# A change to a kernel

A Trainium2 kernel in Tile. Each change is traced through the code before it is run; then its result is given, and at the end why.

## The inputs

From the reference program:

~~~python
D_MODEL = 1024
BATCH = 1
SEQ = 1024
DEPTH = 1
N_META = 16
D_CONV = D_MODEL
CONV_WIDTH = 31
HG_HEADS = 8
HG_DK = 128
HG_DV = D_MODEL // HG_HEADS
D_HK = HG_HEADS * HG_DK
D_HV = HG_HEADS * HG_DV
CHUNK = 64
EPS = 1e-6
SPLIT_SIZES = (D_CONV, D_CONV, D_CONV, D_HK, D_HK, D_HV, D_HV, D_MODEL, D_MODEL)
D_IN = D_CONV * 3 + D_HK * 2 + D_HV * 2 + D_MODEL * 2
kernel_name = "hybrid_conformer_hgrn2_gated_block"
_first_inputs = setup_inputs
_narrow_inputs = setup_inputs
_drawn_inputs = setup_inputs
def setup_inputs(seed: int = 0) -> dict:
    key = jax.random.key(seed)
    ks = jax.random.split(key, 16)
    f32 = jnp.float32
    nrm = lambda k, shape, s: jax.random.normal(k, shape, f32) * s
    return {
        "x": nrm(ks[0], (BATCH, SEQ, D_MODEL), 1.0),
        "meta_tokens": nrm(ks[1], (N_META, D_MODEL), 1.0),
        "norm_g": 1.0 + nrm(ks[2], (DEPTH, D_MODEL), 0.02),
        "w_in": nrm(ks[3], (DEPTH, D_MODEL, D_IN), D_MODEL ** -0.5),
        "conv_w": nrm(ks[4], (DEPTH, CONV_WIDTH, D_CONV), CONV_WIDTH ** -0.5),
        "conv_b": nrm(ks[5], (DEPTH, D_CONV), 0.02),
        "ln_g": 1.0 + nrm(ks[6], (DEPTH, D_CONV), 0.02),
        "ln_b": nrm(ks[7], (DEPTH, D_CONV), 0.02),
        "w_conv_out": nrm(ks[8], (DEPTH, D_CONV, D_MODEL), D_CONV ** -0.5),
        "lb_logits": nrm(ks[9], (DEPTH + 1, D_HK), 0.5),
        "gnorm_g": 1.0 + nrm(ks[10], (DEPTH, D_HV), 0.02),
        "w_rec_out": nrm(ks[11], (DEPTH, D_HV, D_MODEL), D_HV ** -0.5),
        "w_out": nrm(ks[12], (DEPTH, D_MODEL, D_MODEL), D_MODEL ** -0.5),
        "final_g": 1.0 + nrm(ks[13], (D_MODEL,), 0.02),
    }
def setup_inputs(seed=0):
    import zlib
    import numpy as np
    out = dict(_first_inputs(seed))
    spreads = {}
    factors = {'norm_g': 5.198,
     'conv_b': 7.996,
     'ln_g': 8.0,
     'ln_b': 8.0,
     'lb_logits': 3.279,
     'gnorm_g': 8.0,
     'final_g': 2.742}
    for name, (base, spread) in spreads.items():
        noise = np.random.default_rng([zlib.crc32(name.encode()), seed]).standard_normal(out[name].shape)
        drawn = base * np.exp(spread * noise) if base else spread * noise
        out[name] = __import__('jax').numpy.asarray(drawn.astype(out[name].dtype))
    for name, factor in factors.items():
        out[name] = (out[name] * factor).astype(out[name].dtype)
    return out
def setup_inputs(seed=0):
    out = dict(_narrow_inputs(seed))
    wider = {'ln_g': 5.31, 'ln_b': 5.58, 'gnorm_g': 4.03, 'final_g': 3.09}
    for name, times in wider.items():
        mean = out[name].mean()
        out[name] = (mean + times * (out[name] - mean)).astype(out[name].dtype)
    return out
def setup_inputs(seed=0):
    import zlib
    import numpy as np
    out = dict(_drawn_inputs(seed))
    spreads = {}
    factors = {}
    for name, (base, spread) in spreads.items():
        noise = np.random.default_rng([zlib.crc32(name.encode()), seed]).standard_normal(out[name].shape)
        drawn = base * np.exp(spread * noise) if base else spread * noise
        out[name] = __import__('jax').numpy.asarray(drawn.astype(out[name].dtype))
    for name, factor in factors.items():
        out[name] = (out[name] * factor).astype(out[name].dtype)
    return out
~~~

## The kernel

This version passes the check below. Parts that the changes do not touch are left out, as marked.

~~~python
from contextlib import ExitStack
import concourse.bass as bass
import concourse.tile as tile
from concourse import mybir
from concourse.masks import make_identity
from concourse._compat import with_exitstack
F32 = mybir.dt.float32
F32R = mybir.dt.float32r
I32 = mybir.dt.int32
U8 = mybir.dt.uint8
AF = mybir.ActivationFunctionType
ALU = mybir.AluOpType
PSUM = bass.MemoryType.PSUM
P = 128
D = 1024
KT = 8
# ... lines 17 to 47 stand in the diff
    def hg_bank():
        return phg.tile([P, 512], F32, name="hg", tag="hg")
    ident = const.tile([P, P], F32, name="ident")
    make_identity(nc, ident)
    ones = const.tile([P, P], F32, name="ones")
    dve.memset(ones, 1.0)
    inv = const.tile([P, P], F32, name="inv")
    dve.memset(inv, 1.0 / D)
    mk = const.tile([P, 1152], U8, name="mk")
# ... lines 57 to 59 left out
    norm_g, conv_b, ln_g, ln_b, gnorm = (pt[:, i * KT:(i + 1) * KT] for i in range(5))
    lbl = pt[:, 5 * KT:7 * KT]
    cw = pt[:, 7 * KT:].rearrange("p (k t) -> p k t", t=TAPS)
# ... lines 63 to 87 left out
    marks = []
    early = []
    first_loads = []
    def gated(ins, mark):
        tc.add_manual_dep(ins.ins, mark.ins.name,
                          mybir.DependencyInfo(mybir.DependencyClass.NoSync, mybir.DependencyReason.DATA),
                          reason="prefetch distance")
# ... lines 95 to 98 left out
    def split(src, hi, lo):
        act.copy(out=hi, in_=src)
        dve.tensor_tensor(out=lo, in0=src, in1=hi.bitcast(F32), op=ALU.subtract)
    def split_dma(src, hi, lo):
        act.copy(out=hi, in_=src)
        act.activation(out=lo, in_=hi.bitcast(F32), func=AF.Copy, scale=-1.0)
        nc.gpsimd.dma_start(out=lo, in_=src, accum_op=ALU.add)
    def load_w(src, n=KT * P, chain=False, cuts=None, then=None):
        raw = wpool.tile([P, n], F32, name="wraw", tag="wraw", bufs=2)
        hi = wpool.tile([P, n], F32R, name="whi", tag="whi", bufs=3)
        lo = wpool.tile([P, n], F32R, name="wlo", tag="wlo", bufs=3)
        cuts = cuts or (0, n)
        for o0, o1 in zip(cuts, cuts[1:]):
            ld = nc.sync.dma_start(out=raw[:, o0:o1], in_=src[:, o0:o1])
            if chain or len(early) < 4:
                if not chain:
                    early.append(ld)
                in_order(ld)
            (split if chain else split_dma)(raw[:, o0:o1], hi[:, o0:o1], lo[:, o0:o1])
            if then is not None:
                then()
                then = None
        return hi, lo
    w_v0 = []
    xs, xhi, xlo = [], [], []
    s2 = slot("s2")
    def load_x(k):
        x = slot(f"x{k}")
        hi = slot(f"xhi{k}", dt=F32R)
        lo = slot(f"xlo{k}", dt=F32R)
# ... lines 129 to 135 stand in the diff
            act.activation(out=hi[:, p0:p1], in_=x[:, p0:p1], func=AF.Copy, scale=norm_g[:, k:k + 1])
            dve.scalar_tensor_tensor(out=lo[:, p0:p1], in0=x[:, p0:p1], scalar=norm_g[:, k:k + 1],
                                     in1=hi[:, p0:p1].bitcast(F32), op0=ALU.mult, op1=ALU.subtract)
    w_v0.append(load_w(wv[0, 0], chain=True, cuts=(0, 256, KT * P), then=lambda: load_x(0)))
    for k in range(KT):
# ... lines 141 to 146 left out
        else:
            sq = slot("sq")
            act.activation(out=sq, in_=xs[k], func=AF.Square)
            dve.tensor_tensor(out=s2, in0=s2, in1=sq, op=ALU.add)
    vmm = []
    def v_mm(ps, k, c, ws, hi, lo, pair, first, last, shared):
# ... lines 153 to 159 stand in the diff
            mm = pe.matmul(ps, lhsT=b, rhs=whi, start=False, stop=last, **kw)
        else:
            pe.matmul(ps[0:2 * NM], lhsT=pair[k], rhs=whi, start=first, stop=False, **kw)
            mm = pe.matmul(ps[0:NM], lhsT=hi[k][:, 0:NM], rhs=wlo, start=False, stop=last, **kw)
# ... lines 164 to 175 left out
        for c in range(9):
            ps = v0_banks[c // 2][:, (c % 2) * 256:(c % 2 + 1) * 256]
            v_mm(ps, k, c, w_v0, xhi, xlo, xpair, k == 0 and c % 2 == 0, k == KT - 1, True)
    ms = const.tile([P, 9], F32, name="ms")
# ... lines 180 to 186 stand in the diff
    dve.tensor_scalar(out=ms[:, 0:8], in0=pb[:, 0:8], scalar1=EPS, scalar2=None, op0=ALU.add)
    dve.tensor_scalar(out=ms[0:2 * NM, 8:9], in0=pb[0:2 * NM, 8:9], scalar1=EPS, scalar2=None, op0=ALU.add)
    rtok = const.tile([P, 9], F32, name="rtok")
    rsqrt(rtok, ms, 9, "x")
# ... lines 191 to 197 left out
    def bcast_tok(dg):
        res = []
# ... lines 200 to 204 left out
    unit = [0.0]
    def v_evac(q, c, ps, scaled):
        n = P if c < NC else 2 * NM
        for a in range(2):
            src = ps[0:n, a * P:(a + 1) * P]
            h = 2 * q + a
            dst = vt[h][:, c * P:(c + 1) * P] if c < NC else vm[:, h * P:(h + 1) * P]
# ... lines 212 to 229 left out
    v1 = v_quarter(1, w_v1, xhi, xlo, xpair, True)
    for _ in range(16):
        next(v1)
    rbc = slot("rbc")
    dgm = const.tile([NM, NM], F32, name="dgm")
    dve.tensor_scalar(out=dgm, in0=ident[0:NM, 0:NM], scalar1=rtok[0:NM, 8:9], scalar2=None, op0=ALU.mult)
    pb2 = hg_bank()
# ... lines 237 to 261 stand in the diff
    def score(K, Qv, s0, s1, w):
        ps = hg_bank()
        for c in range(NC):
            for i in range(4):
# ... lines 266 to 269 left out
    def put(dst, off, data):
        n = 1
        for d in dst.shape[1:]:
            n *= d
        m = mk[:, off:off + n]
        if len(dst.shape) == 4:
            m = m.rearrange("p (a b c) -> p a b c", b=dst.shape[2], c=dst.shape[3])
        elif len(dst.shape) == 3:
            m = m.rearrange("p (a b) -> p a b", b=dst.shape[2])
        dve.copy_predicated(out=dst, mask=m, data=data)
# ... lines 280 to 283 left out
        TT(out=SP[:, :, 1], in0=Pv[:, :, 2], in1=Pv[:, :, 3], op=ALU.mult)
        TT(out=SP[:, :, 0], in0=Pv[:, :, 1], in1=SP[:, :, 1], op=ALU.mult)
        TT(out=Pn, in0=Pv[:, :, 0], in1=SP[:, :, 0], op=ALU.mult)
    def hgrn(j, Fg, K, QD):
# ... lines 288 to 290 left out
        at = slot("attn", T).rearrange("p (c t) -> p c t", c=NC)
# ... lines 292 to 295 left out
        TT(out=QD[:, 2, :], in0=QD[:, 1, :], in1=F2[:, 1, :], op=M)
# ... lines 297 to 300 left out
        F8 = Fr.rearrange("p (b i1 i0 e) -> p e i0 i1 b", i1=2, i0=2, e=2)
        QD8 = QD.rearrange("p s (b i1 i0) -> p s i0 i1 b", i1=2, i0=2)
        for i0 in range(2):
            for e, s in ((0, 0), (1, 2)):
# ... lines 305 to 311 stand in the diff
        P2v = PA[:, 8:520].rearrange("p (b i) -> p i b", i=4)
        TT(out=QX4[:, 2:7:4], in0=QX4[:, 4:6], in1=P2v[:, 1:3].unsqueeze(3).broadcast_to([P, 2, 128, 2]), op=M)
        TT(out=QX4[:, 3], in0=QX4[:, 6], in1=P2v[:, 1].unsqueeze(2).broadcast_to([P, 128, 2]), op=M)
        adj = ad.rearrange("p c (j e) -> p c e j", e=2)
        put(adj, 0, p1[:, :, 0:32].rearrange("p c (e j) -> p c e j", e=2))
        put(adj[:, :, 1, :], 256, p1[:, :, 32:48])
# ... lines 318 to 323 stand in the diff
        P2t = P2v[:, 0].rearrange("p (b i) -> p i b", i=4)
        for i in range(4):
            TT(out=QYt[:, seg(i), 1:4], in0=QXt[:, 1:4, i],
# ... lines 327 to 334 left out
        TT(out=K8, in0=K8, in1=SP.unsqueeze(3).broadcast_to([P, 130, 3, 2]), op=M)
        P8v = P8[:, 2:130].rearrange("p (b i) -> p i b", i=4)
        TT(out=QY4[:, 2:7:4], in0=QY4[:, 4:6], in1=P8v[:, 1:3].unsqueeze(3).broadcast_to([P, 2, 32, 8]), op=M)
        TT(out=QY4[:, 3], in0=QY4[:, 6], in1=P8v[:, 1].unsqueeze(2).broadcast_to([P, 32, 8]), op=M)
        pv = p2.rearrange("p c (s b e) -> p s c b e", s=6, e=2)
        adv = ad.rearrange("p c (b i e) -> p i c b e", i=4, e=2)
        for g0, g1, i0, off in ((0, 3, 1, 384), (3, 5, 2, 576), (5, 6, 3, 704)):
# ... lines 342 to 348 left out
        TT(out=Qt[:, 1:4], in0=QY4[:, 1:4],
           in1=P8v[:, 0].unsqueeze(1).unsqueeze(3).broadcast_to([P, 3, 32, 8]), op=M)
# ... lines 351 to 355 left out
        TT(out=K32, in0=K32, in1=SP2.unsqueeze(3).broadcast_to([P, 32, 3, 8]), op=M)
        dve.tensor_scalar(out=K[:, 0:8], in0=K[:, 0:8], scalar1=P8[:, 1:2], scalar2=None, op0=M)
        for g0, g1, i0, off in ((0, 3, 1, 768), (3, 5, 2, 960), (5, 6, 3, 1088)):
# ... lines 359 to 395 left out
        for c in range(NC):
            dst = pk[c // 4][:, (c % 4) * P:(c % 4 + 1) * P]
# ... lines 398 to 401 left out
        act.copy(out=KTt[:, 0:512], in_=pk[0])
        act.copy(out=KTt[:, 512:896], in_=pk[1][:, 0:384])
        act.copy(out=KTt[0:2 * NM, 896:1024], in_=pk[1][0:2 * NM, 384:512])
# ... lines 405 to 408 left out
        for c in range(NC):
            dst = pd[c // 4][:, (c % 4) * P:(c % 4 + 1) * P]
# ... lines 411 to 413 left out
            else:
                pe.matmul(dst, lhsT=KTt[:, (c - 1) * P:c * P], rhs=vt[j][:, (c - 1) * P:c * P],
                          start=True, stop=True)
        act.copy(out=S[:, 0:P], in_=dS[0])
        for c in range(1, NC):
# ... lines 419 to 426 stand in the diff
            ps = hg_bank()
            po.append(ps)
            for c in range(4 * b, 4 * b + 4):
                dst = ps[:, (c % 4) * P:(c % 4 + 1) * P]
# ... lines 431 to 438 left out
        dve.tensor_scalar(out=mso, in0=ss, scalar1=1.0 / P, scalar2=EPS, op0=ALU.mult, op1=ALU.add)
        ro = small.tile([P, NC], F32, name="ro")
        rsqrt(ro, mso, NC, "o")
        for b in range(2):
# ... lines 443 to 450 stand in the diff
        for k in range(KT + 1):
            if k < KT:
                h = slot("h")
# ... lines 454 to 459 stand in the diff
            if k > 0:
# ... lines 461 to 471 stand in the diff
                    continue
                o, n, ps = blk
                fs = Fg[:, o:o + n]
                act.activation(out=fs, in_=ps[:, 0:n], func=AF.Sigmoid)
                dve.tensor_scalar(out=fs, in0=fs, scalar1=oml[:, j:j + 1], scalar2=lb[:, j:j + 1],
                                  op0=ALU.mult, op1=ALU.add)
                dve.tensor_scalar(out=K[:, o:o + n], in0=fs, scalar1=-1.0, scalar2=1.0,
                                  op0=ALU.mult, op1=ALU.add)
            head[j] = (Fg, K)
# ... lines 481 to 493 stand in the diff
                TT(out=qv, in0=psv, in1=qv, op=ALU.mult)
            bg.append(hgrn(j, *head.pop(j), QD))
        return run
    def v_job(q):
        def run(ws):
            if not hpair:
                hpair.extend(meta_pair(hh[k], hl[k], f"hpair{k}") for k in range(KT))
            yield from v_quarter(q, ws, hh, hl, hpair, False)
        return run
# ... lines 503 to 511 stand in the diff
                    continue
                o, n, ps = blk
                act.activation(out=sg[:, o:o + n], in_=ps[:, 0:n], func=AF.Sigmoid)
            glu[j] = sg
        return run
    def ga_job(j):
        def run(w):
            a = glu.pop(j)
            for blk in project(w, hh, hl, FB):
                yield
                if blk is None:
# ... lines 523 to 533 stand in the diff
            p0 = max(NM, d)
            dst = cj[:, p0 - NM:T]
            dve.scalar_tensor_tensor(out=dst, in0=a[:, p0 - d:L - d], scalar=cw[:, j, TAPS - 1 - d:TAPS - d],
                                     in1=dst, op0=ALU.mult, op1=ALU.add)
            yield
        if j == 0:
            cs = slot("csum", T)
            nc.gpsimd.tensor_copy(out=cs, in_=cj)
            csum.append(cs)
        else:
            TT(out=csum[0], in0=csum[0], in1=cj, op=ALU.add)
# ... lines 545 to 635 stand in the diff
        for b in range(2):
            ps = hg_bank()
            pe.matmul(ps, lhsT=inv, rhs=s[:, b * 512:(b + 1) * 512], start=True, stop=True)
# ... lines 639 to 651 left out
    def ln_var():
        vs = lnr.pop()
        pv = hg_bank()
        for c in range(NC):
            pe.matmul(pv[:, c:c + 1], lhsT=vs[:, c * P:(c + 1) * P], rhs=inv[:, 0:1], start=True, stop=True)
        mv = const.tile([P, NC], F32, name="mv")
        dve.tensor_scalar(out=mv, in0=pv[:, 0:NC], scalar1=EPS, scalar2=None, op0=ALU.add)
# ... lines 659 to 665 stand in the diff
        pr = lnr
        for j in range(KT):
            for b in range(2):
# ... lines 669 to 688 stand in the diff
                yield
# ... lines 690 to 802 stand in the diff
    xt, yj, fs = {}, {}, {}
    halves2 = (slice(0, 512), slice(512, 1024))
    def residual(ps, c, b, bs):
        TT(out=xt[c][:, bs], in0=xt[c][:, bs], in1=ps, op=ALU.add)
# ... lines 807 to 809 left out
    def finish(c):
        fm = small.tile([P, 1], F32, name="fm")
        TT(out=fm, in0=fs[c][:, 0:1], in1=fs[c][:, 1:2], op=ALU.add)
# ... lines 813 to 817 left out
        for b in range(2):
            bs = slice(b * 512, (b + 1) * 512)
# ... lines 820 to 825 left out
    for c in range(NC):
        xt[c] = slot("xt", D)
        gated(nc.gpsimd.dma_start(out=xt[c], in_=xtok[c * P:(c + 1) * P, :]), marks[-1])
# ... lines 829 to 843 left out
        pieces = halves2 if c < NC - 1 else (slice(0, 512), slice(512, 768), slice(768, 1024))
        for b, bs in enumerate(pieces):
# ... lines 846 to 851 left out
def block_masks():
# ... lines 853 to 859 left out
    parts = [(s == 2 * jj + e + c).transpose(0, 2, 1, 3, 4), (s == 2 * jj + c)]
# ... lines 861 to 867 left out
def kernel(x, meta_tokens, norm_g, w_in, conv_w, conv_b, ln_g, ln_b, w_conv_out,
# ... lines 869 to 872 left out
    A = lambda a: np.ascontiguousarray(np.asarray(a))
    x0 = A(x)[0]
    full = np.concatenate([A(meta_tokens), x0], axis=0)
    W = A(w_in)[0]
# ... lines 877 to 879 left out
    def col(v):
        return A(v).reshape(KT, P).T
    others = np.stack([tiles(W[:, s * D:(s + 1) * D]) for s in (0, 1, 2, 3, 4, 6, 7, 8)])
# ... lines 883 to 889 stand in the diff
        "wro": tiles(A(w_rec_out)[0]),
        "wco": tiles(A(w_conv_out)[0]),
        "wout": A(w_out)[0].reshape(KT, P, D),
# ... lines 893 to 910 left out
~~~

## The check

Each version is built for the chip and then run in the instruction-level simulator with its race detector on. The run must end, and the outputs must be finite and agree with the reference within bounds. A version can fail by a data race, a semaphore race, a deadlock, NaN or inf, wrong values, a read of memory that it has not written, or a refusal by the build. The simulator fills memory that was never written with NaN and refuses most reads of bytes that still belong to an earlier tile. Tile gives a tile its slot at its first write; tiles of one tag take their slots in the order in which the code first writes them, while other ready work may be reordered; a deadlock over slots is found when the kernel is built.

## Change 1, to the kernel above

~~~diff
--- before.py
+++ after.py
@@ -17,31 +17,40 @@
 T = 1024
 NM = 16
 L = T + NM
+LH = 528
+LX = 2 * LH
 NC = 8
 EPS = 1e-6
 TAPS = 31
 MAGIC = 1597463007.0
-FB = ((0, 348), (348, 346), (694, 346))
-RB = ((16, 512), (528, 512))
-SLOTS = 37
+FB = ((0, 264, 0), (264, 264, 264), (LH + NM, 256, LH), (LH + NM + 256, 256, LH + 256))
+RB = ((NM, 512, 0), (LH + NM, 512, 512))
+RB0 = ((0, 512, 0), (512, 512, 512))
+SLOTS = 35
 NSPILL = 6
-HG_GAP = 2.1
-CONV_RATE = 0.7
-GLU_OVER = 22
+HG_GAP = 1.85
+CONV_RATE = 0.57
+SUM_GAP = 3.6
+GLU_OVER = 15
 LN_AT = 3
+LOADS_AHEAD = 7
+SPLITS_AHEAD = 5
 @with_exitstack
 def hybrid_kernel(ctx: ExitStack, tc: tile.TileContext, xT, xtok, wv, wp, wro, wco, wout, prm, fg, msk, out):
     nc = tc.nc
     act, dve, pe = nc.scalar, nc.vector, nc.tensor
     const = ctx.enter_context(tc.tile_pool(name="const", bufs=1))
     big = ctx.enter_context(tc.tile_pool(name="big", bufs=SLOTS))
-    qx = ctx.enter_context(tc.tile_pool(name="qx", bufs=2))
-    wpool = ctx.enter_context(tc.tile_pool(name="wpool", bufs=3))
     small = ctx.enter_context(tc.tile_pool(name="small", bufs=2))
     pmm = ctx.enter_context(tc.tile_pool(name="pmm", bufs=4, space=PSUM))
     phg = ctx.enter_context(tc.tile_pool(name="phg", bufs=4, space=PSUM))
     dram = ctx.enter_context(tc.tile_pool(name="dram", bufs=1, space=bass.MemoryType.DRAM))
-    def slot(name, n=L, dt=F32, parts=P):
+    first = ExitStack()
+    qx = first.enter_context(tc.tile_pool(name="qx", bufs=2))
+    wpool = first.enter_context(tc.tile_pool(name="wpool", bufs=3))
+    def tok(c):
+        return NM + c * P + (NM if c >= 4 else 0)
+    def slot(name, n=LX, dt=F32, parts=P):
         return big.tile([parts, n], dt, name=name, tag="s")
     def mm_bank():
         return pmm.tile([P, 512], F32, name="mm", tag="mm")
@@ -129,7 +138,7 @@
         xs.append(x)
         xhi.append(hi)
         xlo.append(lo)
-        cuts = (0, NM + 2 * P, L) if k == 0 else (0, L)
+        cuts = (0, NM + 2 * P, LX) if k == 0 else (0, LX)
         for p0, p1 in zip(cuts, cuts[1:]):
             in_order(nc.sync.dma_start(out=x[:, p0:p1], in_=xT[:, k, p0:p1]))
         for p0, p1 in zip(cuts, cuts[1:]):
@@ -153,7 +162,7 @@
         whi, wlo = (w[:, (k % 4) * 256:(k % 4 + 1) * 256] for w in ws[k // 4])
         kw = {"skip_group_check": True} if shared else {}
         if c < NC:
-            p0 = NM + c * P
+            p0 = tok(c)
             a, b = hi[k][:, p0:p0 + P], lo[k][:, p0:p0 + P]
             pe.matmul(ps, lhsT=a, rhs=whi, start=first, stop=False, **kw)
             pe.matmul(ps, lhsT=a, rhs=wlo, start=False, stop=False, **kw)
@@ -180,7 +189,7 @@
     dve.memset(ms, 1.0)
     pb = hg_bank()
     for c in range(NC):
-        pe.matmul(pb[:, c:c + 1], lhsT=s2[:, NM + c * P:NM + (c + 1) * P], rhs=inv[:, 0:1], start=True, stop=True)
+        pe.matmul(pb[:, c:c + 1], lhsT=s2[:, tok(c):tok(c) + P], rhs=inv[:, 0:1], start=True, stop=True)
     s2m = const.tile([P, 2, NM], F32, name="s2m")
     dve.tensor_copy(out=s2m, in_=s2[:, 0:NM].unsqueeze(1).broadcast_to([P, 2, NM]))
     pe.matmul(pb[0:2 * NM, 8:9], lhsT=s2m.rearrange("p a n -> p (a n)"), rhs=inv[:, 0:1], start=True, stop=True)
@@ -237,25 +246,29 @@
     gated(pe.matmul(pb2[:, 0:NM], lhsT=ones[0:NM, :], rhs=dgm, start=True, stop=True), vmm[0])
     act.copy(out=rbc[:, 0:NM], in_=pb2[:, 0:NM])
     for b, ps in enumerate(bcast_tok(diag_tok(rtok[:, 0:8]))):
-        act.copy(out=rbc[:, NM + b * 512:NM + (b + 1) * 512], in_=ps)
+        act.copy(out=rbc[:, b * LH + NM:(b + 1) * LH], in_=ps)
+        if b == 0:
+            act.copy(out=rbc[:, LH:LH + NM], in_=ps[:, 512 - NM:512])
+    def wslice(w, k):
+        if isinstance(w, tuple):
+            return w[k // 4][:, (k % 4) * P:(k % 4 + 1) * P]
+        return w[:, k * P:(k + 1) * P]
     def project(w, xh, xl, blocks):
         whi, wlo = w
-        res = []
-        for o, n in blocks:
+        for i, (o, n, dst) in enumerate(blocks):
             ps = mm_bank()
             for k in range(KT):
-                ks = slice(k * P, (k + 1) * P)
-                mm = pe.matmul(ps[:, 0:n], lhsT=whi[:, ks], rhs=xh[k][:, o:o + n], start=(k == 0), stop=False)
-                if not res and k == 0:
+                a, b = wslice(whi, k), wslice(wlo, k)
+                mm = pe.matmul(ps[:, 0:n], lhsT=a, rhs=xh[k][:, o:o + n], start=(k == 0), stop=False)
+                if i == 0 and k == 0:
                     marks.append(mm)
-                pe.matmul(ps[:, 0:n], lhsT=whi[:, ks], rhs=xl[k][:, o:o + n], start=False, stop=False)
-                pe.matmul(ps[:, 0:n], lhsT=wlo[:, ks], rhs=xh[k][:, o:o + n], start=False, stop=(k == KT - 1))
+                pe.matmul(ps[:, 0:n], lhsT=a, rhs=xl[k][:, o:o + n], start=False, stop=False)
+                pe.matmul(ps[:, 0:n], lhsT=b, rhs=xh[k][:, o:o + n], start=False, stop=(k == KT - 1))
                 unit[0] = 3 * n / 2400.0
                 if k < KT - 1:
                     yield None
-            res.append(ps)
-            yield o, n, ps
-    on = [None] * NC
+            yield dst, n, ps
+    oT_d = dram.tile([KT, P, T], F32, name="oT_d")
     TT = dve.tensor_tensor
     def halves(t, m):
         return t.rearrange("p (b two m) -> p b two m", two=2, m=m)
@@ -305,7 +318,7 @@
                 TT(out=QX4[:, i0:i0 + 5:4, :, e], in0=QD8[:, s, i0], in1=F8[:, 0, i0], op=M)
         K2 = K.rearrange("p (j e) -> p e j", e=2)
         TT(out=K2[:, 0, :], in0=K2[:, 0, :], in1=Fg.rearrange("p (j e) -> p e j", e=2)[:, 1, :], op=M)
-        PA = slot("PA")
+        PA = slot("PA", L)
         P2 = PA[:, 0:520]
         TT(out=P2, in0=Fg.rearrange("p (j e) -> p e j", e=2)[:, 0, :],
            in1=Fg.rearrange("p (j e) -> p e j", e=2)[:, 1, :], op=M)
@@ -318,6 +331,7 @@
         yield
         p2 = score(Kr, QX, 1, 7, 8)
         QY = qx.tile([P, 7, 256], F32, name="QY", tag="qx")
+        placed.add(j)
         QY4 = QY.rearrange("p s (b u) -> p s b u", u=8)
         QYt = QY.rearrange("p s (b i e) -> p s i b e", i=4, e=2)
         QXt = QX.rearrange("p s (b i e) -> p s i b e", i=4, e=2)
@@ -419,8 +433,7 @@
             dve.scalar_tensor_tensor(out=S[:, c * P:(c + 1) * P], in0=S[:, (c - 1) * P:c * P],
                                      scalar=Pm[:, c - 1:c], in1=dS[c], op0=ALU.mult, op1=ALU.add)
         yield
-        o_n = slot(f"o{j}", T)
-        on[j] = o_n
+        o_n = slot("on", T)
         ss = small.tile([P, NC], F32, name="ss")
         po = []
         for b in range(2):
@@ -443,8 +456,17 @@
             TT(out=o_n[:, b * 512:(b + 1) * 512].rearrange("p (c v) -> p c v", c=4),
                in0=po[b].rearrange("p (c v) -> p c v", c=4),
                in1=ro[:, 4 * b:4 * b + 4].unsqueeze(2).broadcast_to([P, 4, P]), op=ALU.mult)
-        done.add(j)
+        yield
+        oT = slot("oT", T)
+        for b in range(2):
+            ps = hg_bank()
+            for c in range(4):
+                s = (4 * b + c) * P
+                pe.transpose(ps[:, c * P:(c + 1) * P], o_n[:, s:s + P], ident)
+            act.activation(out=oT[:, b * 512:(b + 1) * 512], in_=ps, func=AF.Copy, scale=gnorm[:, j:j + 1])
+        nc.gpsimd.dma_start(out=oT_d[j], in_=oT)
     hh, hl, hpair = [], [], []
+    h_d = dram.tile([KT, P, LX], F32, name="h_d")
     jobs = []
     def normalise():
         hs = []
@@ -454,6 +476,7 @@
                 dve.scalar_tensor_tensor(out=h, in0=xs[k], scalar=norm_g[:, k:k + 1], in1=rbc,
                                          op0=ALU.mult, op1=ALU.mult)
                 hs.append(h)
+                nc.gpsimd.dma_start(out=h_d[k], in_=h)
                 hh.append(slot(f"hh{k}", dt=F32R))
                 hl.append(slot(f"hl{k}", dt=F32R))
                 act.copy(out=hh[k], in_=h)
@@ -461,11 +484,11 @@
                 TT(out=hl[k - 1], in0=hs[k - 1], in1=hh[k - 1].bitcast(F32), op=ALU.subtract)
             yield
     head = {}
-    done = set()
+    placed = set()
     def f_job(j):
         def run(w):
-            Fg = slot("F")
-            K = slot("K")
+            Fg = slot("F", L)
+            K = slot("K", L)
             for blk in project(w, hh, hl, FB):
                 yield
                 if blk is None:
@@ -481,13 +504,15 @@
         return run
     def q_job(j):
         def run(w):
+            while j > 0 and j - 1 not in placed:
+                step(bg)
             QD = qx.tile([P, 3, 512], F32, name="QD", tag="qx")
             for blk in project(w, hh, hl, RB):
                 yield
                 if blk is None:
                     continue
                 o, n, ps = blk
-                h0 = (o - NM) // 2
+                h0 = o // 2
                 qv = QD[:, 0:2, h0:h0 + n // 2].rearrange("p e j -> p j e")
                 psv = ps.rearrange("p (j e) -> p j e", e=2)
                 act.activation(out=qv, in_=psv, func=AF.Sigmoid)
@@ -503,9 +528,15 @@
     conv = [None] * KT
     csum = []
     glu = {}
+    def conv_start(j, a):
+        cj = slot(f"c{j}", T)
+        conv[j] = cj
+        dve.tensor_scalar(out=cj, in0=a[:, NM:L], scalar1=cw[:, j, TAPS - 1:TAPS], scalar2=conv_b[:, j:j + 1],
+                          op0=ALU.mult, op1=ALU.add)
+        cbg.append(conv_taps(j, a, cj))
     def gb_job(j):
         def run(w):
-            sg = slot("gsig")
+            sg = slot("glu", L)
             for blk in project(w, hh, hl, FB):
                 yield
                 if blk is None:
@@ -523,11 +554,7 @@
                     continue
                 o, n, ps = blk
                 TT(out=a[:, o:o + n], in0=a[:, o:o + n], in1=ps[:, 0:n], op=ALU.mult)
-            cj = slot(f"c{j}", T)
-            conv[j] = cj
-            dve.tensor_scalar(out=cj, in0=a[:, NM:L], scalar1=cw[:, j, TAPS - 1:TAPS], scalar2=conv_b[:, j:j + 1],
-                              op0=ALU.mult, op1=ALU.add)
-            cbg.append(conv_taps(j, a, cj))
+            conv_start(j, a)
         return run
     def conv_taps(j, a, cj):
         for d in range(1, TAPS):
@@ -545,91 +572,313 @@
         if j < NSPILL:
             nc.gpsimd.dma_start(out=c_d[j], in_=cj)
         yield
+    bg, cbg = [], []
+    count = [0.0, 0.0, 0.0]
+    def step(q):
+        while q:
+            try:
+                next(q[0])
+                return True
+            except StopIteration:
+                q.pop(0)
+        return False
+    def drain(q):
+        while step(q):
+            pass
+    def tick():
+        count[0] += unit[0]
+        if count[0] >= HG_GAP:
+            count[0] = 0.0
+            step(bg)
+        count[1] += CONV_RATE * unit[0]
+        while count[1] >= 1.0:
+            count[1] -= 1.0
+            step(cbg)
+        count[2] += unit[0]
+        if count[2] >= SUM_GAP:
+            count[2] = 0.0
+            step(sbg)
+    SECT = {"glu": (1, 0), "rec": (5, 7), "z": (2, 6)}
+    sums = {kind: dram.tile([4, KT, P, 512], F32, name=f"sum_{kind}") for kind in SECT}
+    def blk(kind, r, h, j0, j1):
+        return wp[SECT[kind][r], j0:j1, :, h * 512:(h + 1) * 512].rearrange("j p n -> p j n")
+    def weight_sums():
+        batches = []
+        for kind, j0, j1 in (("rec", 0, 2), ("glu", 1, 3), ("rec", 2, 4), ("glu", 3, 5), ("rec", 4, 6),
+                             ("glu", 5, 8), ("rec", 6, 8), ("z", 0, 2), ("z", 2, 4),
+                             ("z", 4, 6), ("z", 6, 8)):
+            s = [sums[kind][i, j0:j1].rearrange("j p n -> p j n") for i in range(4)]
+            a = {(r, h): blk(kind, r, h, j0, j1) for r in range(2) for h in range(2)}
+            batches.append((
+                ((s[0], a[1, 0]), (s[2], a[1, 0]), (s[1], a[0, 0]), (s[3], a[0, 1])),
+                ((s[0], a[1, 1]), (s[2], a[0, 0])),
+                ((s[1], s[0]),),
+                ((s[3], s[1]),)))
+        for t in range(len(batches) + 3):
+            for st in range(4):
+                if 0 <= t - st < len(batches):
+                    for dst, src in batches[t - st][st]:
+                        if st == 0:
+                            nc.sync.dma_start(out=dst, in_=src)
+                        else:
+                            nc.gpsimd.dma_start(out=dst, in_=src, accum_op=ALU.add)
+                        yield
+    sbg = [weight_sums()]
+    for j in range(NC):
+        jobs.append(([wp[4, j]], f_job(j)))
+        jobs.append(([wp[3, j]], q_job(j)))
+        if j in (1, 3):
+            q = j // 2 + 2
+            jobs.append(([wv[q, 0], wv[q, 1]], v_job(q)))
+    jobs.append(([wp[1, 0]], gb_job(0)))
+    jobs.append(([wp[0, 0]], ga_job(0)))
+    for i in range(2):
+        mf = slot("mf", 576)
+        nc.gpsimd.dma_start(out=mf, in_=msk[:, i * 576:(i + 1) * 576])
+        nc.gpsimd.tensor_copy(out=mk[:, i * 576:(i + 1) * 576], in_=mf)
+    nrm = normalise()
+    for i, _ in enumerate(v1):
+        if i % 6 == 0:
+            next(nrm, None)
+    for _ in nrm:
+        pass
+    def execute(job):
+        fn, w = job
+        for _ in fn(w):
+            tick()
+    pending = None
+    for srcs, fn in jobs:
+        ws = [load_w(s) for s in srcs]
+        if pending is not None:
+            execute(pending)
+        pending = (fn, ws[0] if len(ws) == 1 else ws)
+    execute(pending)
+    drain(bg)
+    drain(sbg)
+    first.close()
+    hp = ctx.enter_context(tc.tile_pool(name="hp", bufs=6, reuse_waits="tile"))
+    def half(name, tag, bufs, dt=F32):
+        return hp.tile([P, 512], dt, name=name, tag=tag, bufs=bufs)
+    def work(name="e"):
+        return half(name, "e", 6)
+    units, pieces = [], []
+    raws, splits = [], []
+    def take(m):
+        while len(raws) < min(m + LOADS_AHEAD, len(pieces)):
+            raw = half("wr", "wr", 6)
+            nc.sync.dma_start(out=raw, in_=pieces[len(raws)])
+            raws.append(raw)
+        while len(splits) < min(m + SPLITS_AHEAD, len(pieces)):
+            hi = half("wh", "wh", 7, F32R)
+            lo = half("wl", "wl", 7, F32R)
+            split_dma(raws[len(splits)], hi, lo)
+            raws[len(splits)] = None
+            splits.append((hi, lo))
+        w = splits[m]
+        splits[m] = None
+        return w
+    tt = {4: [], 5: [], 6: []}
+    def h_sums():
+        for k in range(4):
+            ha, hb = slot("ha"), slot("hb")
+            nc.sync.dma_start(out=ha, in_=h_d[k])
+            nc.sync.dma_start(out=hb, in_=h_d[k + 4])
+            t56 = slot("t56").rearrange("p (a n) -> p a n", a=2)
+            t74 = slot("t74").rearrange("p (a n) -> p a n", a=2)
+            b11, b12, b21, b22 = ha[:, 0:LH], ha[:, LH:LX], hb[:, 0:LH], hb[:, LH:LX]
+            TT(out=t56[:, 0], in0=b11, in1=b12, op=ALU.subtract)
+            TT(out=t56[:, 1], in0=t56[:, 0], in1=b22, op=ALU.add)
+            TT(out=t74[:, 0], in0=b22, in1=b12, op=ALU.subtract)
+            TT(out=t74[:, 1], in0=t56[:, 1], in1=b21, op=ALU.subtract)
+            for i, src in ((6, t56[:, 1]), (5, t56[:, 0]), (4, t74[:, 1])):
+                t = slot(f"t{i}_{k}", dt=F32R).rearrange("p (a n) -> p a n", a=2)
+                split_dma(src, t[:, 0], t[:, 1])
+                tt[i].append(t)
+            split_dma(t74[:, 0], hh[k][:, LH:LX], hl[k][:, LH:LX])
+    def b11(k):
+        return hh[k][:, 0:LH], hl[k][:, 0:LH]
+    def b21(k):
+        return hh[k + 4][:, 0:LH], hl[k + 4][:, 0:LH]
+    def b22(k):
+        return hh[k + 4][:, LH:LX], hl[k + 4][:, LH:LX]
+    def t7(k):
+        return hh[k][:, LH:LX], hl[k][:, LH:LX]
+    def tcomb(i):
+        return lambda k: (tt[i][k][:, 0], tt[i][k][:, 1])
+    parity = [0]
+    def strassen(m0, cols, put):
+        if len(cols) == 1:
+            parity[0] ^= 1
+            alloc = [(mm_bank, hg_bank)[parity[0]]]
+        else:
+            alloc = [mm_bank, hg_bank]
+        C = range(len(cols))
+        def product(i, ps, mov, start=True):
+            whi, wlo = take(m0 + i)
+            for c, (o, n) in enumerate(cols):
+                for k in range(4):
+                    a, b = whi[:, k * P:(k + 1) * P], wlo[:, k * P:(k + 1) * P]
+                    xh, xl = (m[:, o:o + n] for m in mov(k))
+                    mm = pe.matmul(ps[c], lhsT=a, rhs=xh, start=start and k == 0, stop=False, skip_group_check=True)
+                    if i == 0 and c == 0 and k == 0:
+                        marks.append(mm)
+                    pe.matmul(ps[c], lhsT=a, rhs=xl, start=False, stop=False, skip_group_check=True)
+                    pe.matmul(ps[c], lhsT=b, rhs=xh, start=False, stop=k == 3, skip_group_check=True)
+                    unit[0] = 3 * n / 2400.0
+                    yield
+        def banks():
+            return [alloc[c]()[:, 0:n] for c, (o, n) in enumerate(cols)]
+        def tmp():
+            return [work()[:, 0:n] for o, n in cols]
+        X = banks()
+        yield from product(0, X, b11)
+        v = tmp()
+        for c in C:
+            act.copy(out=v[c], in_=X[c])
+        W = banks()
+        yield from product(1, W, tcomb(6))
+        for c in C:
+            TT(out=v[c], in0=v[c], in1=W[c], op=ALU.subtract)
+        yield from product(2, X, b21, False)
+        for c in C:
+            put(0, c, X[c])
+        Y = banks()
+        yield from product(3, Y, t7)
+        w = tmp()
+        for c in C:
+            TT(out=w[c], in0=v[c], in1=Y[c], op=ALU.add)
+        Z = banks()
+        yield from product(4, Z, tcomb(5))
+        for c in C:
+            TT(out=w[c], in0=w[c], in1=Z[c], op=ALU.add)
+            put(3, c, w[c])
+        yield from product(5, Y, tcomb(4), False)
+        u = tmp()
+        for c in C:
+            TT(out=u[c], in0=v[c], in1=Y[c], op=ALU.add)
+            put(2, c, u[c])
+        yield from product(6, Z, b22, False)
+        for c in C:
+            TT(out=v[c], in0=v[c], in1=Z[c], op=ALU.add)
+            put(1, c, v[c])
+    c_d = dram.tile([KT, P, T], F32, name="c_d")
+    rec_d = dram.tile([KT, P, T], F32, name="rec_d")
+    gmr_d = dram.tile([KT, P, T], F32, name="gmr_d")
+    sz_d = dram.tile([KT, P, T], F32, name="sz_d")
+    gmc_d = dram.tile([KT, P, T], F32, name="gmc_d")
+    grec_d = dram.tile([KT, P, T], F32, name="grec_d")
+    def glu_unit(j):
+        def run(m0):
+            a = slot("glu", L)
+            neg = {}
+            def put(q, c, src):
+                if q < 2:
+                    if q == 0:
+                        dst = a[:, c * 264:(c + 1) * 264]
+                    else:
+                        dst = a[:, LH:LH + 248] if c == 0 else a[:, LH + 248:L]
+                        src = src[:, NM:264] if c == 0 else src
+                    act.activation(out=dst, in_=src, func=AF.Sigmoid)
+                    if q == 1:
+                        low = neg[c][:, NM:264] if c == 0 else neg[c]
+                        dve.scalar_tensor_tensor(out=dst, in0=low, scalar=-1.0, in1=dst, op0=ALU.mult, op1=ALU.mult)
+                elif q == 2:
+                    dst = a[:, c * 264:(c + 1) * 264]
+                    dve.scalar_tensor_tensor(out=dst, in0=src, scalar=-1.0, in1=dst, op0=ALU.mult, op1=ALU.mult)
+                else:
+                    neg[c] = src
+            yield from strassen(m0, ((0, 264), (264, 264)), put)
+            conv_start(j, a)
+        return run
+    def gate_unit(dst1, dst2, j, with_o):
+        def run(m0):
+            if with_o:
+                oT = slot("oT2", T)
+                gated(nc.sync.dma_start(out=oT, in_=oT_d[j]), marks[-1])
+            def put(q, c, src):
+                b = slice((q % 2) * 512, (q % 2 + 1) * 512)
+                if q < 2:
+                    dst = work("g1") if q == 0 else src
+                    act.activation(out=dst, in_=src, func=AF.Silu)
+                    if with_o:
+                        TT(out=dst, in0=dst, in1=oT[:, b], op=ALU.mult)
+                        nc.sync.dma_start(out=dst1[j][:, b], in_=dst)
+                    else:
+                        nc.scalar.dma_start(out=dst1[j][:, b], in_=dst)
+                else:
+                    act.activation(out=src, in_=src, func=AF.Sigmoid, scale=-1.0)
+                    nc.scalar.dma_start(out=dst2[j][:, b], in_=src)
+            yield from strassen(m0, ((NM, 512),), put)
+        return run
+    def add_pair(kind, j, fn):
+        units.append((len(pieces), fn))
+        a = {(r, h): wp[SECT[kind][r], j][:, h * 512:(h + 1) * 512] for r in range(2) for h in range(2)}
+        s = [sums[kind][i, j] for i in range(4)]
+        pieces.extend([a[0, 0], s[1], a[0, 1], s[2], s[0], a[1, 1], s[3]])
+    def add_plain(srcs, fn):
+        units.append((len(pieces), fn))
+        for src in srcs:
+            pieces.extend([src[:, 0:512], src[:, 512:1024]])
+    def take_tile(m):
+        a, b = take(m), take(m + 1)
+        return (a[0], b[0]), (a[1], b[1])
+    rh, rl = [], []
+    def rec_reload():
+        for k in range(KT):
+            r = slot(f"r{k}", T)
+            nc.sync.dma_start(out=r, in_=rec_d[k])
+            hi, lo = slot(f"rh{k}", T, F32R), slot(f"rl{k}", T, F32R)
+            split_dma(r, hi, lo)
+            rh.append(hi)
+            rl.append(lo)
     def c_reload():
         for j in range(NSPILL):
             cj = slot(f"cr{j}", T)
             gated(nc.gpsimd.dma_start(out=cj, in_=c_d[j]), marks[-1])
             conv[j] = cj
-    rh, rl = [], []
-    def g_job(j):
-        def run(w):
-            while j not in done:
-                step(bg)
-            rec = slot("rec", T)
-            po = []
-            for b in range(2):
-                ps = hg_bank()
-                for c in range(4):
-                    s = (4 * b + c) * P
-                    pe.transpose(ps[:, c * P:(c + 1) * P], on[j][:, s:s + P], ident)
-                po.append(ps)
-            i = -1
-            for blk in project(w, hh, hl, RB):
-                yield
-                if blk is None:
-                    continue
-                o, n, ps = blk
-                i += 1
-                sg = rec[:, i * 512:(i + 1) * 512]
-                act.activation(out=sg, in_=ps, func=AF.Silu)
-                dve.scalar_tensor_tensor(out=rec[:, i * 512:(i + 1) * 512], in0=po[i], scalar=gnorm[:, j:j + 1],
-                                         in1=sg, op0=ALU.mult, op1=ALU.mult)
-            hi = slot(f"rh{j}", T, F32R)
-            lo = slot(f"rl{j}", T, F32R)
-            split(rec, hi, lo)
-            rh.append(hi)
-            rl.append(lo)
+    def ro_evac(j, o, n, ps, sm):
+        TT(out=sm[o // 512], in0=sm[o // 512], in1=ps, op=ALU.mult)
+        nc.gpsimd.dma_start(out=grec_d[j][:, o:o + n], in_=sm[o // 512])
+    def load_halves(src, name):
+        res = []
+        for b in range(2):
+            t = work(name)
+            gated(nc.sync.dma_start(out=t, in_=src[:, b * 512:(b + 1) * 512]), marks[-1])
+            res.append(t)
+        return res
+    def ro_first(j0):
+        def run(m0):
+            ws = [take_tile(m0), take_tile(m0 + 2)]
+            sm = [load_halves(gmr_d[j0], "gr"), load_halves(gmr_d[j0 + 1], "gr")]
+            ps = [[mm_bank() for b in range(2)] for e in range(2)]
+            for k in range(KT):
+                for e in range(2):
+                    a, l = (wslice(w, k) for w in ws[e])
+                    for b in range(2):
+                        bs = slice(b * 512, (b + 1) * 512)
+                        mm = pe.matmul(ps[e][b], lhsT=a, rhs=rh[k][:, bs], start=k == 0, stop=False)
+                        if k == 0 and e == 0 and b == 0:
+                            marks.append(mm)
+                        pe.matmul(ps[e][b], lhsT=a, rhs=rl[k][:, bs], start=False, stop=False)
+                        pe.matmul(ps[e][b], lhsT=l, rhs=rh[k][:, bs], start=False, stop=k == KT - 1)
+                        unit[0] = 0.64
+                        yield
+            for e in range(2):
+                for b in range(2):
+                    ro_evac(j0 + e, b * 512, 512, ps[e][b], sm[e])
         return run
-    gate = {}
-    grec_d = dram.tile([KT, P, T], F32, name="grec_d")
-    c_d = dram.tile([KT, P, T], F32, name="c_d")
-    gmc = {}
-    def mr_job(j):
-        def run(w):
-            sm = slot("smr", T)
-            for blk in project(w, hh, hl, RB):
-                yield
-                if blk is None:
-                    continue
-                o, n, ps = blk
-                act.activation(out=sm[:, o - NM:o - NM + n], in_=ps, func=AF.Sigmoid)
-            gate[j] = sm
-        return run
-    RB0 = ((0, 512), (512, 512))
-    def ro_job(j):
-        def run(w):
-            sm = gate.pop(j)
+    def ro_unit(j):
+        def run(m0):
+            w = take_tile(m0)
+            sm = load_halves(gmr_d[j], "gr")
             for blk in project(w, rh, rl, RB0):
                 yield
-                if blk is None:
-                    continue
-                o, n, ps = blk
-                TT(out=sm[:, o:o + n], in0=sm[:, o:o + n], in1=ps, op=ALU.mult)
-            nc.gpsimd.dma_start(out=grec_d[j], in_=sm)
-        return run
-    sz = [None] * KT
-    def z_job(j):
-        def run(w):
-            sz[j] = slot(f"sz{j}", T)
-            for blk in project(w, hh, hl, RB):
-                yield
-                if blk is None:
-                    continue
-                o, n, ps = blk
-                act.activation(out=sz[j][:, o - NM:o - NM + n], in_=ps, func=AF.Silu)
-        return run
-    def mc_job(j):
-        def run(w):
-            sm = slot("smc", T)
-            for blk in project(w, hh, hl, RB):
-                yield
-                if blk is None:
-                    continue
-                o, n, ps = blk
-                act.activation(out=sm[:, o - NM:o - NM + n], in_=ps, func=AF.Sigmoid)
-            gmc[j] = sm
+                if blk is not None:
+                    o, n, ps = blk
+                    ro_evac(j, o, n, ps, sm)
         return run
     ch, cl = [], []
+    lnr = []
     def ln_stats():
         s = csum.pop()
         pm = []
@@ -659,7 +908,6 @@
         rv = const.tile([P, NC], F32, name="rv")
         rsqrt(rv, mv, NC, "ln")
         lnr.append(diag_tok(rv))
-    lnr = []
     def ln_bcast():
         lnr[:] = bcast_tok(lnr[0])
     def ln_apply():
@@ -669,20 +917,19 @@
                 cb = conv[j][:, b * 512:(b + 1) * 512]
                 TT(out=cb, in0=cb, in1=pr[b], op=ALU.mult)
             act.activation(out=conv[j], in_=conv[j], func=AF.Silu, scale=ln_g[:, j:j + 1], bias=ln_b[:, j:j + 1])
-            TT(out=sz[j], in0=sz[j], in1=conv[j], op=ALU.mult)
-    def csplit():
-        for j in range(KT):
-            hi = slot(f"ch{j}", T, F32R)
-            lo = slot(f"cl{j}", T, F32R)
-            split(sz[j], hi, lo)
+            sz = slot("sz", T)
+            gated(nc.gpsimd.dma_start(out=sz, in_=sz_d[j]), marks[-2])
+            TT(out=sz, in0=sz, in1=conv[j], op=ALU.mult)
+            hi, lo = slot(f"ch{j}", T, F32R), slot(f"cl{j}", T, F32R)
+            split(sz, hi, lo)
             ch.append(hi)
             cl.append(lo)
     mh, ml = [], []
-    def co_job(j):
-        def run(w):
-            sm = gmc.pop(j)
-            gr = slot("gr2", T)
-            gated(nc.gpsimd.dma_start(out=gr, in_=grec_d[j]), marks[-1])
+    def co_unit(j):
+        def run(m0):
+            w = take_tile(m0)
+            sm = load_halves(gmc_d[j], "gc")
+            gr = load_halves(grec_d[j], "gd")
             hi = slot(f"mh{j}", T, F32R)
             lo = slot(f"ml{j}", T, F32R)
             for blk in project(w, ch, cl, RB0):
@@ -690,113 +937,68 @@
                 if blk is None:
                     continue
                 o, n, ps = blk
-                bs = slice(o, o + n)
-                TT(out=sm[:, bs], in0=sm[:, bs], in1=ps, op=ALU.mult)
-                TT(out=gr[:, bs], in0=gr[:, bs], in1=sm[:, bs], op=ALU.add)
-                split(gr[:, bs], hi[:, bs], lo[:, bs])
+                b, bs = o // 512, slice(o, o + n)
+                TT(out=sm[b], in0=sm[b], in1=ps, op=ALU.mult)
+                TT(out=gr[b], in0=gr[b], in1=sm[b], op=ALU.add)
+                split(gr[b], hi[:, bs], lo[:, bs])
             mh.append(hi)
             ml.append(lo)
         return run
-    bg, cbg = [], []
-    count = [0.0, 0.0]
-    def step(q):
-        while q:
-            try:
-                next(q[0])
-                return True
-            except StopIteration:
-                q.pop(0)
-        return False
-    def drain(q):
-        while step(q):
-            pass
-    def tick():
-        count[0] += unit[0]
-        if count[0] >= HG_GAP:
-            count[0] = 0.0
-            step(bg)
-        count[1] += CONV_RATE * unit[0]
-        while count[1] >= 1.0:
-            count[1] -= 1.0
-            step(cbg)
     def simple(fn):
-        def run(w):
+        def run(m0):
             fn()
             yield
         return run
-    def glu_jobs(j):
-        jobs.append(([wp[1, j]], gb_job(j)))
-        jobs.append(([wp[0, j]], ga_job(j)))
-    for j in range(NC):
-        jobs.append(([wp[4, j]], f_job(j)))
-        jobs.append(([wp[3, j]], q_job(j)))
-        if j in (1, 3):
-            q = j // 2 + 2
-            jobs.append(([wv[q, 0], wv[q, 1]], v_job(q)))
-    glu_jobs(0)
-    mid = [([wp[5, j]], g_job(j)) for j in range(NC)]
+    order = []
+    nglu = 1
+    for i in range(16):
+        order.append(("rec", i) if i < 8 else ("z", i - 8))
+        if (i + 1) * 7 // GLU_OVER >= nglu and nglu < KT:
+            order.append(("glu", nglu))
+            nglu += 1
+    for kind, j in order:
+        if kind == "glu":
+            add_pair(kind, j, glu_unit(j))
+        elif kind == "rec":
+            add_pair(kind, j, gate_unit(rec_d, gmr_d, j, True))
+        else:
+            add_pair(kind, j, gate_unit(sz_d, gmc_d, j, False))
+    add_plain([], simple(rec_reload))
+    add_plain([wro[0], wro[1]], ro_first(0))
+    add_plain([], simple(c_reload))
+    for j in range(2, KT):
+        if j == LN_AT:
+            add_plain([], simple(lambda: drain(cbg)))
+            add_plain([], simple(ln_stats))
+        if j == LN_AT + 3:
+            add_plain([], simple(ln_var))
+        if j == LN_AT + 4:
+            add_plain([], simple(ln_bcast))
+            add_plain([], simple(ln_apply))
+        add_plain([wro[j]], ro_unit(j))
     for j in range(KT):
-        mid += [([wp[7, j]], mr_job(j)), ([wro[j]], ro_job(j))]
-    nglu = 1
-    for i, job in enumerate(mid):
-        jobs.append(job)
-        if (i + 1) * 7 // GLU_OVER >= nglu and nglu < KT:
-            glu_jobs(nglu)
-            nglu += 1
-    jobs.append(([], simple(c_reload)))
-    for j in range(KT):
-        jobs.append(([wp[2, j]], z_job(j)))
-        if j == LN_AT:
-            jobs.append(([], simple(lambda: drain(cbg))))
-            jobs.append(([], simple(ln_stats)))
-        if j == LN_AT + 3:
-            jobs.append(([], simple(ln_var)))
-    for j in range(KT):
-        if j == 0:
-            jobs.append(([], simple(ln_bcast)))
-            jobs.append(([], simple(ln_apply)))
-        jobs.append(([wp[6, j]], mc_job(j)))
-    jobs.append(([], simple(csplit)))
-    for j in range(KT):
-        jobs.append(([wco[j]], co_job(j)))
-    for i in range(2):
-        mf = slot("mf", 576)
-        nc.gpsimd.dma_start(out=mf, in_=msk[:, i * 576:(i + 1) * 576])
-        nc.gpsimd.tensor_copy(out=mk[:, i * 576:(i + 1) * 576], in_=mf)
-    nrm = normalise()
-    for i, _ in enumerate(v1):
-        if i % 6 == 0:
-            next(nrm, None)
-    for _ in nrm:
-        pass
-    def execute(job):
-        fn, w = job
-        for _ in fn(w):
+        add_plain([wco[j]], co_unit(j))
+    h_sums()
+    for m0, fn in units:
+        for _ in fn(m0):
             tick()
-    pending = None
-    for srcs, fn in jobs:
-        ws = [load_w(s) for s in srcs]
-        if pending is not None:
-            execute(pending)
-        pending = (fn, ws[0] if len(ws) == 1 else ws)
-    execute(pending)
     fgt = slot("fgt", T)
     gated(nc.sync.dma_start(out=fgt, in_=fg), marks[-2])
     wo = []
     for k in range(KT):
-        raw = wpool.tile([P, D], F32, name="wraw", tag="wraw", bufs=2)
-        gated(nc.sync.dma_start(out=raw, in_=wout[k]), marks[-3])
-        if k < 2:
-            hi = wpool.tile([P, D], F32R, name="whi", tag="whi", bufs=3)
-            lo = wpool.tile([P, D], F32R, name="wlo", tag="wlo", bufs=3)
+        if k < 3:
+            his, los = [[half(n, n, 7, F32R) for _ in range(2)] for n in ("wh", "wl")]
         else:
-            hi = slot(f"woh{k}", D, F32R)
-            lo = slot(f"wol{k}", D, F32R)
-        split(raw, hi, lo)
-        wo.append((hi, lo))
+            his, los = [[t[:, 0:512], t[:, 512:1024]] for t in (slot(f"woh{k}", D, F32R), slot(f"wol{k}", D, F32R))]
+        for b in range(2):
+            raw = half("wr", "wr", 6)
+            gated(nc.sync.dma_start(out=raw, in_=wout[k][:, b * 512:(b + 1) * 512]), marks[-3])
+            split(raw, his[b], los[b])
+        wo.append((his, los))
     def out_mm(ps, c, bs, k):
         a, l = mh[k][:, c * P:(c + 1) * P], ml[k][:, c * P:(c + 1) * P]
-        whi, wlo = (w[:, bs] for w in wo[k])
+        b, o = bs.start // 512, bs.start % 512
+        whi, wlo = (w[b][:, o:o + bs.stop - bs.start] for w in wo[k])
         pe.matmul(ps, lhsT=a, rhs=whi, start=(k == 0), stop=False)
         pe.matmul(ps, lhsT=a, rhs=wlo, start=False, stop=False)
         pe.matmul(ps, lhsT=l, rhs=whi, start=False, stop=(k == KT - 1))
@@ -883,7 +1085,7 @@
     wi = W[:, 5 * D:6 * D]
     cw = A(conv_w)[0]
     arrays = {
-        "xT": full.T.reshape(KT, P, L).transpose(1, 0, 2),
+        "xT": np.concatenate([full[:LH], full[LH - NM:]], axis=0).T.reshape(KT, P, LX).transpose(1, 0, 2),
         "xtok": x0,
         "wv": wi.reshape(2, 4, P, 4, 256).transpose(3, 0, 2, 1, 4).reshape(4, 2, P, 1024),
         "wp": others,
~~~

### Trace

1. The diff in order.
- Constants: the token axis becomes LX = 1056 (two halves of 528); SLOTS drops from 37 to 35; new FB, RB, RB0 and pacing numbers.
- `qx` and `wpool` move to an ExitStack that can be closed; `tok(c)` is added; `slot` defaults to LX.
- x cuts, `v_mm`, the `pb` matmuls, `rbc` and `project` follow the new layout. PA, F and K are pinned to L.
- hgrn adds `placed`, transposes to `oT` and stores `oT_d`. `normalise` stores `h_d`.
- `q_job` waits on `placed`. `weight_sums` builds DRAM sums.
- The `hp` pool replaces `qx`/`wpool`; `strassen`, glu, gate, ro and co units replace the old jobs.
- The wout weights use half tiles. The host xT repeats 16 columns.

2. Token layout. Host: `full[:528]`, then `full[512:]`, 528 rows, in total 1056. `tok(0)`=16, `tok(3)`=400, `tok(4)`=544, `tok(7)`+128=1056. `rbc`: 0:16 meta, 16:528 from bank 0, 528:544 from `ps[:, 496:512]`, 544:1056 from bank 1. Columns 528:544 are full rows 512..527, which are x tokens 496..511, so the scales match and every byte of `rbc` is written before `normalise` reads it.

3. FB: sources 0:264, 264:528, 544:800, 800:1056; destinations 0, 264, 528, 784, ending at 1040 = L. RB gives destinations 0 and 512, and `h0 = o // 2` fits. Each block's last yield is now (dst, n, ps), and the users drop the old `- NM`.

4. Does `q_job`'s loop spin for ever? `bg.append(hgrn(...))` ends `q_job(j-1)`, and that generator runs `placed.add` before finishing, so the loop ends. Two qx buffers: QY(j-1) takes QD(j-1)'s slot and QD(j) takes QX(j-1)'s. Whether `Qt` draws from qx is on an omitted line; nothing printed shows it.

5. Weight sums. Stages: s0=a10, s2=a10, s1=a00, s3=a01; then s0+=a11, s2+=a00; then s1+=s0; then s3+=s1. Stage order in the `t` loop puts each source after its own completion: batch 0 runs stages at t=0,1,2,3. Accumulating DMAs need the completion semaphore of the earlier one, as the Trainium skill's DMA page warns; these are DRAM tiles, and Tile emits the semaphores. Accumulation is issued from gpsimd, the legal queue. Coverage: rec 0..7, glu 1..7, z 0..7, matching the pairs added later.

6. Algebra, treating the second weight row as negated. Winograd: S1=-s0, S2=-s1, S3=s2, S4=s3. T1=-(b11-b12), T2=t6, T3=b22-b12, T4=t6-b21.
- `v = X - W` = P1+P6.
- X later adds a01·b21: C11.
- `w = v + Y + Z` = P1+P6+P7+P5: C22.
- Y gains a11·t4 = -P4, so u = C21.
- Z gains s3·b22, so v ends as C12.
Piece order `a00, s1, a01, s2, s0, a11, s3` fits products 0..6. The second row is negative, closed by `scale=-1.0` in the gate and `scalar=-1.0` in the glu.

7. PSUM reuse. X is read by `act.copy`, then product 2 adds with start=False. Start was raised once per bank and each column set has its own bank, so the bits stay set over those columns; engine reads do not alter them. W, Y and Z are separate banks: four of one pool, or four of each pool for glu. Both pools hold four, and hgrn is drained.

8. glu writes. Order of `put` is 0, 3, 2, 1. q=3 stores `neg`, used in q=1. q=1, c=0: 528:776 from columns 16:264; c=1: 776:1040, 264 wide. Tag "e" holds v, w, u twice = 6 of 6; the next unit's v waits for tiles whose reads are all already traced. In the gate case it is v, g1, w, u: 4.

9. `h_sums` overwrites `hh[k][:, LH:LX]` with t7. Who still wants b12? It is read from `h_d`, and no later unit uses it; b11, b21 and b22 remain intact. `split_dma` with an F32R target is a cast plus accumulate, again on gpsimd.

10. Slots. `h_sums`: 16 + 12 + glu and c0 = 30, plus ha, hb, t56, t74 = 34. Units: 28 + csum, a, c_j, oT2; by glu 7, c6 joins and oT2 is gone: 32. `ln_apply` at j=7: rh/rl 16, ch/cl 16, sz, conv7 = 34. co: 32 + fgt. The wo tiles wait for ch, read by units already traced. In the first phase x/xhi/xlo 24, four vt if they are slots, rbc, and `normalise` can reach about 37; the surplus waits for v1's matmuls, which need no later slot once vt 2 and 3 are first written.

11. Weight tiles. `ro_first` takes four pieces; `take(m0+3)` splits up to m0+7, eight tiles against 7 bufs. Is that a cycle? The eighth split waits for m0, freed by `ro_first`'s matmuls, which need rh, rl, four mm banks and pieces m0..m0+3 only. Other ready work may pass it, so this is a stall and not a deadlock. Raw: at most two unsplit of six.

12. c_reload reads `c_d[5]`: has conv 5 been traced? The glu units follow gates 2, 4, 6, 8, 10, 12, 14. glu 5 ends near 11·17.92+5·18.48 = 289.5; 31 steps at 0.57 need 54, so it ends near 344. c_reload comes after about 436. Backlog does not grow: 56.9·0.57 = 32 steps per glu against 31. `drain(cbg)` precedes `ln_stats`.

13. `c_d` is named in `conv_taps` but assigned later; conv 0 is queued only after `ga_job(0)`'s last tick, and cbg is next stepped inside the units. `lnr`, `bg`, `cbg` and `sbg` exist before their first use. Rebinding `pieces` at the tail comes after the last `take`.

14. Space. First phase: 35·4224 = 147840, wpool 32768, qx 14336 = 194944. Second: 147840 + 26·2048 = 201088. The earlier version used 37·4160 + 47104 = 201024, only 64 bytes less. About 208 KiB is about 212,800, leaving about 11,700 for const and small; the const tiles ident, ones, inv, mk and pt alone come to about 3.9 KiB. The total cannot be fully formed, but growth is 64 bytes. `first.close()` comes after all users are traced, and the stack order is last in, first out. What `reuse_waits="tile"` does is not printed.

15. Tail: `out_mm` picks half `bs.start // 512`, offset 0 or 256, for the 256-wide pieces. wo k<3 holds 6 of 7 wh and wl. No issue.

16. Weighing. No fault followed through. The riskiest access is the accumulation onto X, Y and Z after engines read them, closed by start being given only once per bank. Next are the memory handover to `hp` and the 64-byte growth, both partly unseen. The forecast is a pass.

Verdict before the run: it passes the check (chance of passing: 77 in 100).

### Result

The version passed the check. It also gave the right result on a Trainium2 chip.

## Why change 1 passed

A near version deadlocked:

~~~text
DeadlockException: Deadlock detected!
Tile QX_4606 (needed by I-4607, InstTensorTensor from kernel.py::318) is waiting for a slot of tag 'qx' of pool 'qx' (bufs=2); all of that tag's slots are held by QD_4108, QD_4501.
Tile mm_4926 (needed by I-4927, InstMatmult from kernel.py::262) is waiting for a slot of tag 'mm' (without tag= or offset=, a tile's tag is its name) of pool 'pmm' (bufs=4); all of that tag's slots are held by mm_4700, mm_4798, mm_4837, mm_4880.
If the tiles on a line above must be live at the same time, raise bufs= for their tag or give some of them another tag.
  line 1105, in kernel: with tile.TileContext(nc) as tc:
~~~

From that version to this one:

~~~diff
--- before.py
+++ after.py
@@ -29,5 +29,5 @@
 SLOTS = 35
 NSPILL = 6
-HG_GAP = 2.1
+HG_GAP = 1.85
 CONV_RATE = 0.57
 SUM_GAP = 3.6
@@ -332,4 +332,5 @@
         p2 = score(Kr, QX, 1, 7, 8)
         QY = qx.tile([P, 7, 256], F32, name="QY", tag="qx")
+        placed.add(j)
         QY4 = QY.rearrange("p s (b u) -> p s b u", u=8)
         QYt = QY.rearrange("p s (b i e) -> p s i b e", i=4, e=2)
@@ -484,4 +485,5 @@
             yield
     head = {}
+    placed = set()
     def f_job(j):
         def run(w):
@@ -503,4 +505,6 @@
     def q_job(j):
         def run(w):
+            while j > 0 and j - 1 not in placed:
+                step(bg)
             QD = qx.tile([P, 3, 512], F32, name="QD", tag="qx")
             for blk in project(w, hh, hl, RB):
@@ -602,5 +606,5 @@
         batches = []
         for kind, j0, j1 in (("rec", 0, 2), ("glu", 1, 3), ("rec", 2, 4), ("glu", 3, 5), ("rec", 4, 6),
-                             ("glu", 5, 7), ("rec", 6, 8), ("glu", 7, 8), ("z", 0, 2), ("z", 2, 4),
+                             ("glu", 5, 8), ("rec", 6, 8), ("z", 0, 2), ("z", 2, 4),
                              ("z", 4, 6), ("z", 6, 8)):
             s = [sums[kind][i, j0:j1].rearrange("j p n -> p j n") for i in range(4)]
~~~

The easiest place to break is the two-slot tag `qx`. hgrn(j-1) reads QD(j-1) while writing QX, so both slots are then in use. QY needs QD(j-1)'s slot, and QD(j) must come after.

The near version lacked `while j > 0 and j - 1 not in placed`. Its message shows QX_4606 waiting while QD_4108 and QD_4501 hold both slots. Only `q_job` makes QD tiles, one per job, so these are the QDs of two q jobs, and the second was first written before the first one's QX. QD_4108 is freed only by hgrn reads, among them the TensorTensor writes into QX. QD_4501 is last read by the following hgrn, queued behind in `bg`. The `mm` line is likely downstream of this.

Here `q_job` steps `bg` until `placed.add(j)` has run. A step returns only at a yield, and the writes into `QYt` come before the next one, so QX and QY are first written before QD(j). `HG_GAP = 1.85` also steps `bg` more often, but only the loop guarantees the order. The third edit only merges two glu batches of `weight_sums` and touches no `qx` tile. Whether any of the edits alone would pass is not run.

The deciding rule, first-write order within a tag, is part of the stated check; the message shows the waiting QX and the two QDs that hold both slots.

The trace in hindsight. Step 4 came closest: it gave the slot order, but asked whether the loop spins and never named the deadlock it prevents.

Step 11 is false: "at most two unsplit of six". `take(0)` issues 7 loads before any split, and later calls reach 3. The seventh load only waits for the first split.

Step 12 is false: "56.9·0.57 = 32 steps per glu". Two gates and one glu take 2·17.92 + 18.48 = 54.32, giving 30.96 steps against 31, so backlog grows by about 0.04 per glu; conv 5 still ends near 344, before 436.

Step 14's "about 3.9 KiB" is slightly off: the five named tiles take 512 + 512 + 512 + 1152 + 1216 = 3904 bytes, about 3.8 KiB.

Steps 4, 10 and 14 leaned on left-out lines, and step 10's "about 37" is a guess. The pass settles, for the build and simulator, the doubts over Qt, space and the pool handover.

To carry over. When background generators and foreground jobs share a tag with few slots, list the first writes in code order. Check that no later job's tile comes before a tile the earlier generator still needs, and that a loop guarantees this rather than pacing alone.
